# A change to a kernel

A Trainium2 kernel in Tile. Each change is traced through the code before it is run; then its result is given, and at the end why.

## The inputs

From the reference program:

~~~python
D_MODEL = 1024
BATCH = 1
SEQ = 256
DEPTH = 2
N_HEADS = 16
HEAD_DIM = D_MODEL // N_HEADS
D_FF = 4 * D_MODEL
N_A_LAYERS = DEPTH // 2
N_B_LAYERS = DEPTH - N_A_LAYERS
MOBA_BLOCK = 256
MOBA_TOPK = 3
MOBA_Q_CHUNK = 16
FOX_Q_BLOCK = 128
RMS_EPS = 1e-6
NEG_INF = -1e30
DEPTH_2 = 1
EXPAND = 2
D_MIX = EXPAND * D_MODEL
D_SSD = D_MIX // 2
D_MLA = D_MIX - D_SSD
SSD_HEAD_DIM = 64
SSD_HEADS = D_SSD // SSD_HEAD_DIM
SSD_GROUPS = 2
SSD_HPG = SSD_HEADS // SSD_GROUPS
SSD_STATE = 128
CONV_WIDTH = 4
CHUNK = 128
MLA_HEADS = 8
QK_NOPE = 64
QK_ROPE = 32
QK_DIM = QK_NOPE + QK_ROPE
V_HEAD = D_MLA // MLA_HEADS
Q_LORA = 384
KV_LORA = 256
ROPE_THETA = 10000.0
Q_BLOCK = 128
D_FF_2 = 2816
N_MOD = 9
EPS = 1e-6
D_CONV = D_SSD + 2 * SSD_GROUPS * SSD_STATE
IN_WIDTHS = (D_SSD, D_SSD, SSD_GROUPS * SSD_STATE, SSD_GROUPS * SSD_STATE,
             SSD_HEADS, Q_LORA, KV_LORA, QK_ROPE)
D_IN_PROJ = sum(IN_WIDTHS)
IN_SPLITS = tuple(int(v) for v in np.cumsum(IN_WIDTHS)[:-1])
def setup_inputs(seed=0):
    out = dict(first_inputs(seed))
    for name, value in second_inputs(seed + 1).items():
        if name != "x":
            out[name + "_2"] = value
    return out
def setup_inputs(seed=0):
    import zlib
    import numpy as np
    out = dict(_drawn_inputs(seed))
    spreads = {}
    factors = {'attn_norm': 8.0,
     'kv_norm': 8.0,
     'mlp_norm': 3.275,
     'final_norm': 2.708,
     'conv_b_2': 7.442,
     'd_skip_2': 7.442,
     'ssd_norm_w_2': 3.302,
     'q_norm_w_2': 8.0,
     'kv_norm_w_2': 3.142,
     'mla_norm_w_2': 3.257,
     'norm_ffn2_2': 3.438}
    for name, (base, spread) in spreads.items():
        noise = np.random.default_rng([zlib.crc32(name.encode()), seed]).standard_normal(out[name].shape)
        drawn = base * np.exp(spread * noise) if base else spread * noise
        out[name] = __import__('jax').numpy.asarray(drawn.astype(out[name].dtype))
    for name, factor in factors.items():
        out[name] = (out[name] * factor).astype(out[name].dtype)
    return out
~~~

## The kernel

This version passes the check below. Parts that the changes do not touch are left out, as marked.

~~~python
import math
from contextlib import ExitStack
import concourse.bass as bass
import concourse.tile as tile
from concourse import mybir
from concourse._compat import with_exitstack
from concourse.bass_isa import ReduceOp
F32 = mybir.dt.float32
F32R = mybir.dt.float32r
I32 = mybir.dt.int32
AF = mybir.ActivationFunctionType
OP = mybir.AluOpType
AX = mybir.AxisListType
S = 256
D = 1024
H = 16
NEG = -1e30
EPS = 1e-6
TP = 128
F2 = 2816
D_CONV = 1536
INV_FREQ = [10000.0 ** (-i / 16.0) for i in range(16)]
@with_exitstack
def kernel_body(ctx: ExitStack, tc: tile.TileContext, a: dict, out: bass.AP):
    nc = tc.nc
    PE, ACT, DVE, POOL = nc.tensor, nc.scalar, nc.vector, nc.gpsimd
    def pool(name, bufs, **kw):
        return ctx.enter_context(tc.tile_pool(name=name, bufs=bufs, **kw))
    WB, RB = 5, 5
    const = pool("const", 1)
    rawp = pool("rawp", RB)
    whp = pool("whp", WB)
    res = pool("res", 1)
    b4 = pool("b4", 5)
    s2 = pool("s2", 3)
    adap = pool("adap", 2)
    tiny = pool("tiny", 18)
    trp = pool("trp", 4)
    cbp = pool("cbp", 3)
    dram = pool("dram", 1, space=bass.MemoryType.DRAM)
    psa = pool("psa", 4, space=bass.MemoryType.PSUM)
    psm = pool("psm", 4, space=bass.MemoryType.PSUM)
    ctx.enter_context(tc.manual_schedule())
    def acc_ps(shape=(TP, 512)):
        return psa.tile(list(shape), F32, tag="acc", name="acc")
    def mm_ps(shape=(TP, 512)):
        return psm.tile(list(shape), F32, tag="mm", name="mm")
    BUFS = {"x": 4, "q": 12, "m": 10, "ra": 3, "rb": 6, "pr": 3, "pT": 4, "gm": 3, "rr": 1}
    def sb(tag, shape=(TP, 512), dt=F32, name=None):
        return s2.tile(list(shape), dt, tag=tag, name=name or tag, bufs=BUFS[tag])
    def big(shape=(TP, D), name="b", dt=F32):
        return b4.tile(list(shape), dt, tag="b", name=name)
    def tt(shape, name="t", dt=F32):
        return tiny.tile(list(shape), dt, tag="t", name=name)
    def f(ap):
        return ap.bitcast(F32)
    def tok(t):
        return slice(t * TP, (t + 1) * TP)
    def cols(s):
        return slice(s * 512, (s + 1) * 512)
    sides = []
    def start(gen):
        s = [gen, 1]
        sides.append(s)
        return s
    def advance(s):
        try:
            s[1] = next(s[0]) or 1
        except StopIteration:
            sides.remove(s)
    def tick():
        for s in list(sides):
            s[1] -= 1
            if s[1] <= 0:
                advance(s)
    def finish(*some):
        while any(s in sides for s in some):
            for s in some:
                if s in sides:
                    advance(s)
    def after_all(*some):
        while any(s in sides for s in some):
            yield 1
    plan = []
    ready = {}
    at = {"dma": 0, "prep": 0, "live": 0}
# ... lines 87 to 104 left out
    def load_ahead(most=RB):
        while at["dma"] < min(len(plan), at["prep"] + most):
            e = plan[at["dma"]]
            if e[0] is None:
                j, half, kk = e[1:]
                raw = rawp.tile([TP, 2, 512], F32, tag="raw", name="raw")
                src = a["w_ada_2"][0, kk * 256:(kk + 1) * 256, j * D + half * 512:j * D + half * 512 + 512]
            else:
                w, r, m, c0, n = e[:5]
                raw = rawp.tile([TP, m, n], F32, tag="raw", name="raw")
# ... lines 115 to 123 left out
    def prepare():
        i = at["prep"]
        raw, e = ready.pop(i), plan[i]
# ... lines 127 to 131 left out
        if e[6]:
            ready[i] = []
            for k in range(m):
                hi, lo = pair("q", (TP, n))
                ACT.copy(hi, raw[:, k])
                DVE.tensor_tensor(lo, raw[:, k], f(hi), op=OP.subtract)
                ready[i].append((hi, lo))
# ... lines 139 to 141 left out
        else:
            hi = whp.tile([TP, m, n], F32R, tag="wh", name="wh")
            lo = whp.tile([TP, m, n], F32R, tag="wl", name="wl")
        if gain is None:
            ACT.copy(hi, raw)
            (POOL if i in on_pool else DVE).tensor_tensor(lo, raw, f(hi), op=OP.subtract)
        else:
# ... lines 149 to 169 left out
    def done(i):
        ready.pop(i)
        if not (plan[i][6] or plan[i][7]):
            at["live"] -= 1
    def by_t(xT, t):
        return [(x[0][:, j, tok(t)], x[1][:, j, tok(t)]) for x in xT for j in range(4)]
    def part(p, xs, ws, first, last):
        for n, ((xh, xl), (wh, wl)) in enumerate(zip(xs, ws)):
            PE.matmul(p, lhsT=xh, rhs=wh, start=first and n == 0, stop=False)
            PE.matmul(p, lhsT=xh, rhs=wl, start=False, stop=False)
            PE.matmul(p, lhsT=xl, rhs=wh, start=False, stop=last and n == len(ws) - 1)
    def by_token(idx, xs, ps, first=True, last=True, token_first=False, after=None, before=None):
        at_k = [sum(plan[i][2] for i in idx[:n]) for n in range(len(idx))]
        order = [(n, t) for t in range(2) for n in range(len(idx))] if token_first else \
            [(n, t) for n in range(len(idx)) for t in range(2)]
        for n, t in order:
# ... lines 186 to 190 left out
            if t == 1:
                done(idx[n])
            if after is not None and n == len(idx) - 1:
                after(t)
            tick()
    def by_feature(idx, xT, ps, before=None):
# ... lines 197 to 213 left out
    def pair(tag, shape=(TP, 512)):
        return sb(tag, shape, F32R, tag + "h"), sb(tag, shape, F32R, tag + "l")
    def split(hi, lo, src):
        ACT.copy(hi, src)
        DVE.tensor_tensor(lo, src, f(hi), op=OP.subtract)
    def transposed_into(hi, lo, blocks):
        p = mm_ps((TP, len(blocks), TP))
        for j, b in enumerate(blocks):
            PE.transpose(p[:, j, :], b, ident)
        split(hi, lo, p)
    def blocks(x, n=4):
        return [x[:, k * TP:(k + 1) * TP] for k in range(n)]
    def transposed(bl, tag):
        hi, lo = pair(tag, (TP, len(bl), TP))
        transposed_into(hi, lo, bl)
        return [(hi[:, j, :], lo[:, j, :]) for j in range(len(bl))]
    def new_xT():
        return [pair("x", (TP, 4, S)) for _ in range(2)]
    def into_xT(xT, t, s, bl):
        if not xT:
            xT += new_xT()
        hi, lo = xT[s]
        transposed_into(hi[:, :, tok(t)], lo[:, :, tok(t)], bl)
    def hidden_part(q):
        hi, lo = pair("m", (TP, 2, S))
        split(hi, lo, q)
        return [(hi[:, j, :], lo[:, j, :]) for j in range(2)]
    def by_block(hT):
        return lambda t: [(x[:, tok(t)], y[:, tok(t)]) for x, y in hT]
    def square_sum(ss, i, x, n):
        junk = sb("ra", name="junk")
        ACT.activation(out=junk[:, 0:x.shape[1]], in_=x, func=AF.Square, scale=n ** -0.5, accum_out=ss[:, i:i + 1])
    def mean_square(parts, n, eps=EPS):
        ss = tt((TP, 2), "ss")
        for i, x in enumerate(parts):
            square_sum(ss, i, x, n)
        return total(ss, len(parts), eps)
    def total(ss, n, eps):
        v = tt((TP, 1), "v")
        if n == 2:
            POOL.tensor_scalar(v, ss[:, 0:1], ss[:, 1:2], eps, op0=OP.add, op1=OP.add)
        else:
            POOL.tensor_scalar(v, ss[:, 0:1], eps, None, op0=OP.add)
        return v
    def rsqrt(v):
        y = tt((TP, 1), "y")
        POOL.tensor_tensor(y, v, minus_half, op=OP.pow)
        return y
    def warm(func):
        ACT.activation(out=tt((TP, 1), "warm"), in_=minus_half, func=func)
    def halves(x):
        return [x[:, 0:512], x[:, 512:1024]]
    def row_bc(src, n, dst, queue=None):
        (queue or nc.gpsimd).dma_start(dst, src.unsqueeze(0).to_broadcast([TP, n]))
        return dst
# ... lines 269 to 282 left out
    ident = const.tile([TP, TP], F32)
    POOL.memset(ident, 0.0)
    POOL.affine_select(out=ident, in_=ident, pattern=[[-1, TP]], compare_op=OP.not_equal,
                       fill=1.0, base=0, channel_multiplier=1)
    minus_half = const.tile([TP, 1], F32)
    POOL.memset(minus_half, -0.5)
    h = [res.tile([TP, D], F32, name=f"h{t}") for t in range(2)]
    def columns(n, parts, queue):
        rows = sb("ra", (TP, TP), name="rows")
        r = 0
        for src in parts:
            m = src.shape[0]
            queue.dma_start(rows[r:r + m, :], src)
            r += m
        c = const.tile([TP, n], F32, name=f"cols{n}")
        p = mm_ps((TP, n))
        PE.transpose(p, rows[0:n, :], ident[0:n, 0:n])
        DVE.tensor_copy(c, p)
        return c
    def col_list(c, i, n):
        return [c[:, i + k:i + k + 1] for k in range(n)]
    def keep_warm(n):
        p = mm_ps((TP, TP))
        for _ in range(n):
            PE.transpose(p, ident, ident)
# ... lines 308 to 311 left out
    cols1 = const.tile([TP, 24], F32)
    cols2 = const.tile([TP, 89], F32)
    g_mlp = [col_list(cols1, 0, 8), col_list(cols1, 8, 8)]
    g_kv = col_list(cols1, 16, 8)
    def plan_attention(qkv, w_o):
        ids = {}
        for g in range(2):
            for n in ((2, 0, 1) if g == 0 else (0, 1, 2)):
                w, c0, gain = qkv[n]
                ids["qkv"[n], g] = slab(w, 0, 8, c0 + g * 512, 512, gain)
        for g in range(2):
            for s in range(2):
                ids["o", g, s] = slab(w_o, g * 512, 4, s * 512, 512)
        return ids
    def first_slabs(w, c0, n):
        return slab(w, 0, 6, c0, n, m=2, early=3)
    def plan_hidden(ups, w_down, cuts, rate, after=0, ahead=None, following=None):
        up, down = [], []
        for j in range(len(cuts) + 1):
# ... lines 331 to 344 left out
    MLP_CUTS = [(j * 512, 512) for j in range(8)]
    FFN_CUTS = [(0, 512), (2560, 256)] + [(j * 512, 512) for j in range(1, 5)]
# ... lines 347 to 356 left out
    X = {"dt": first["X"] + slab(w_in, 6 * TP, 2, 2560, 400), "ckv": slab(w_in, 0, 8, 2960, 288, m=2),
# ... lines 358 to 379 left out
    ones = const.tile([TP, TP], F32)
    POOL.memset(ones, 1.0)
    upper = const.tile([TP, TP], F32)
    POOL.affine_select(out=upper, in_=ones, pattern=[[1, TP]], compare_op=OP.is_ge,
                       fill=0.0, base=0, channel_multiplier=-1)
    after = const.tile([TP, TP], F32)
    POOL.affine_select(out=after, in_=ones, pattern=[[-1, TP]], compare_op=OP.is_gt,
                       fill=0.0, base=0, channel_multiplier=1)
    dist = const.tile([TP, S], F32)
    POOL.iota(dist, pattern=[[-1, S]], base=TP, channel_multiplier=1, allow_small_or_imprecise_dtypes=True)
    POOL.affine_select(out=dist, in_=dist, pattern=[[-1, S]], compare_op=OP.is_ge, fill=1e32,
                       base=TP, channel_multiplier=1)
    mask = const.tile([TP, S], F32)
    POOL.memset(mask, 0.0)
    POOL.affine_select(out=mask, in_=mask, pattern=[[-1, S]], compare_op=OP.is_ge, fill=NEG,
                       base=TP, channel_multiplier=1)
    ada = {}
    def ada_begin(n):
        acc = adap.tile([TP, 512], F32, tag="ada", name="ada")
        for q in range(2):
            i = 2 * n + q
            ACT.mul(acc[:, q * 256:(q + 1) * 256], b_ada, ident[:, i:i + 1])
        return acc
    def ada_step(raw, j, half, kk):
        n = 2 * j + half
        if kk == 0:
            if half == 0:
                ada[j] = dram.tile([1, D], F32, name=f"mod{j}")
# ... lines 408 to 422 left out
    def modulation(j):
        m = big(name="mod")
        nc.sync.dma_start(m, ada[j].to_broadcast([TP, D]))
        def gain():
            for s in range(2):
                g = row_bc(norm2[j // 3][cols(s)], 512, sb("rb", name="gn"), nc.sync)
                yield 6
                DVE.scalar_tensor_tensor(out=m[:, cols(s)], in0=m[:, cols(s)], scalar=1.0, in1=g,
                                         op0=OP.add, op1=OP.mult)
        if j % 3 == 1:
            start(gain())
        return m
    BY_HALF = (0, 0), (1, 0), (0, 1), (1, 1)
    PACE = [(3, 1, 3, 3, 8), (2, 1, 2, 4, 1), (3, 2, 3, 6, 2)]
    def attention(halves_, scores, biased, values, put, ready_v=lambda: True, pace=None, give=None):
        sc, pT = {}, {}
        spacing, waits = pace[0], pace[1:]
# ... lines 440 to 443 left out
            pr = sb("pr", (TP, nh, (t + 1) * TP))
# ... lines 445 to 460 left out
            o = sb("pT", (TP, nh * (t + 1), TP))
# ... lines 462 to 472 left out
        def weigh(i, o_T, rs):
            t, nh = halves_[i][:2]
            vs = values(i)
            o = mm_ps((TP, nh, vs[0][0].shape[1]))
            for j in range(nh):
                for kb in range(t + 1):
                    PE.matmul(o[:, j, :], lhsT=o_T[:, j * (t + 1) + kb, :], rhs=vs[j][kb], start=kb == 0, stop=kb == t)
            put(i, o, rs)
# ... lines 481 to 499 left out
    HALVES = [(0, 4, 0, 0), (0, 4, 0, 1), (1, 2, 0, 0), (1, 2, 0, 1), (1, 2, 4, 0), (1, 2, 4, 1)]
    def heads_attention(g, q, k, v, bias, mixT):
        mix = [None, None]
        def head(i, j):
            return HALVES[i][2] + HALVES[i][3] + 2 * j
        def scores(i):
# ... lines 506 to 517 left out
            return {i: got[0], i + 1: got[1]}
        def biased(i, pr, sc):
            t, nh = HALVES[i][:2]
            if bias is None:
# ... lines 522 to 528 left out
            for j in range(nh):
                hd = 8 * g + head(i, j)
                DVE.scalar_tensor_tensor(out=pr[:, j, :], in0=sc[:, j, :], scalar=bias["query"][:, t, hd:hd + 1], in1=mk,
                                         op0=OP.add, op1=OP.add)
        def give(i, pT):
            t, nh, h0, _ = HALVES[i]
            o = mm_ps((TP, nh, TP))
# ... lines 536 to 547 left out
        def run():
            yield 3
            yield from attention(HALVES, scores, biased, None, None, lambda: len(v) == 2, PACE[g], give)
# ... lines 551 to 553 left out
        def before(t, k):
            finish(chains[t][k // 4])
# ... lines 556 to 563 left out
                y = sb("ra", (TP, TP), name="rstdb")
# ... lines 565 to 570 left out
            r = sb("rr", (TP, S), name="rrow")
# ... lines 572 to 578 left out
            def before0(t, k):
                if g == 0:
                    before(t, k)
                    if t == 1 and second:
                        second.pop()()
                    if t == 1 and k == 4:
                        rt.append(start(roots(ps, v)))
                        if layer == 1:
                            start_bias()
            by_token(ids["v", g], lambda t: by_t(xT, t), ps, before=before0,
                     after=lambda t: g and evacuate(t, ps, v))
        def evacuate(t, ps, v):
            o = sb("q", name="vtok")
            ACT.mul(o, ps[t], rstd[t])
            v.append(o)
        def queries(n, g, before=()):
            ps = [acc_ps((TP, 2, S)) for _ in range(2)]
            by_feature(ids[n, g], xT, ps)
            finish(*before)
            got = []
            for p in ps:
                o = sb("q", (TP, 2, S), name=n + "T")
                DVE.scalar_tensor_tensor(out=o, in0=p, scalar=0.125 if n == "q" else 1.0,
                                         in1=rrow[0].unsqueeze(1).to_broadcast([TP, 2, S]), op0=OP.mult, op1=OP.mult)
                got.append(o)
            return got
# ... lines 605 to 609 left out
        def start_bias():
            fb.append(start(forget_bias(xT, rstd, bias)))
# ... lines 612 to 623 left out
        def last_mix(t):
            while len(mixT[1][t]) < 4:
                advance(chain1)
            return mixT[1][t]
        def update(t, s):
            DVE.tensor_tensor(h[t][:, cols(s)], acc[t][s], h[t][:, cols(s)], op=OP.add)
            next_chain(t, s)
        token_first([ids["o", 1, s] for s in range(2)], last_mix, acc, False, update, BY_HALF)
    def one_tile(ids, xs, acc, s):
        def products(t):
            n = 0
            for i in ids:
                ws = take(i)
                part(acc[t][s], xs(t)[n:n + len(ws)], ws, False, False)
                n += len(ws)
                if t == 1:
                    done(i)
                tick()
        products(0)
        return lambda: products(1)
# ... lines 644 to 685 left out
        def square(t, s):
            yield 2
            square_sum(ss[t], s, h[t][:, cols(s)], D)
            if s == 1:
                vs[t].append(total(ss[t], 2, EPS))
        def go(t, s):
            chains[t][s] = start(chain(t, s))
        return chains, go
    def residual_chain(first=False):
        xT, vs = [], [[], []]
        chains, go = raw_chain(xT, [None, None], vs, first)
        return xT, vs, chains, go
# ... lines 698 to 724 left out
            def before(k):
                if j == 0:
                    finish(chains[0][k // 4], chains[1][k // 4])
# ... lines 728 to 734 left out
                r = sb("ra", (TP, 2, S), name="relu")
                ACT.activation(out=r, in_=p, func=AF.Relu)
                q = sb("rb", (TP, 2, S), name="sq")
# ... lines 738 to 740 left out
        def update(t, s, p):
            DVE.scalar_tensor_tensor(out=h[t][:, cols(s)], in0=p, scalar=r2[t], in1=h[t][:, cols(s)],
                                     op0=OP.mult, op1=OP.add)
            next_chain(t, s)
        hidden(plans, MLP_CUTS, up, update, order)
    def forget_bias(xT, rstd, bias):
# ... lines 747 to 753 left out
        fT = sb("ra", (H, S), name="fT")
# ... lines 755 to 770 left out
        lfn = sb("ra", (TP, 2, TP), name="lfn")
# ... lines 772 to 776 left out
        pT = mm_ps((TP, S))
        for t in range(2):
            PE.matmul(p[:, t, :], lhsT=upper, rhs=lf[:, t, :], start=True, stop=t == 0)
            PE.matmul(pT[:, tok(t)], lhsT=lfn[:, t, :], rhs=upper, start=True, stop=t == 0)
            if t == 1:
                PE.matmul(p[:, t, :], lhsT=ones, rhs=lf[:, 0, :], start=False, stop=True)
                PE.matmul(pT[:, tok(t)], lhsT=lfn[:, 0, :], rhs=ones, start=False, stop=True)
        bias["query"] = c = const.tile([TP, 2, H], F32, name="c")
        ACT.copy(c, p)
        bias["key"] = k = const.tile([TP, S], F32R, name="ck")
        ACT.copy(k, pT)
        for i in (32, 96):
            DVE.tensor_tensor(k[i:i + 32], pT[i:i + 32], f(k[i:i + 32]), op=OP.subtract)
    const_tiles = {n: const.tile([TP, H], F32, name=n) for n in ("bf_bc", "dtb_bc", "a_bc", "ds_bc")}
    bf_bc, dtb_bc, a_bc, ds_bc = const_tiles.values()
    c_act = const.tile([TP, 8], F32)
    b_ada = const.tile([TP, 256], F32)
    sin = const.tile([TP, 2, 16], F32)
    cos = const.tile([TP, 2, 16], F32)
    wf = [const.tile([TP, 8, H], F32R, name=n) for n in ("wfh", "wfl")]
    def fill_columns(c, parts):
        rows = sb("rb", (TP, TP), name="rows")
        r = 0
        for src in parts:
            m = src.shape[0]
            nc.gpsimd.dma_start(rows[r:r + m, :], src)
            r += m
        yield 12
        p = mm_ps((TP, r))
        PE.transpose(p, rows[0:r, :], ident[0:r, 0:r])
        DVE.tensor_copy(c, p)
    head_of = []
    def heads_of():
        e = tt((TP, H), "e")
        POOL.tensor_tensor(e, ident[:, 0:H], ident[:, 32:32 + H], op=OP.add)
        for i in (64, 96):
            POOL.tensor_tensor(e, e, ident[:, i:i + H], op=OP.add)
        for g in range(2):
            x = big((TP, 8, TP), "of", F32R)
            POOL.tensor_copy(x, e[:, 8 * g:8 * g + 8].unsqueeze(2).to_broadcast([TP, 8, TP]))
            head_of.append(x)
    def setup():
        yield 8
        yield from fill_columns(cols1, [a["mlp_norm"].rearrange("l (k p) -> (l k) p", p=TP),
                                        a["kv_norm"].rearrange("(k p) -> k p", p=TP)])
        raw = sb("rb", (TP, 8, H), name="wf")
        nc.gpsimd.dma_start(raw, a["w_f"].rearrange("(k p) f -> p k f", p=TP))
        for n, t in (("b_f", bf_bc), ("dt_bias_2", dtb_bc), ("a_log_2", a_bc), ("d_skip_2", ds_bc)):
            row_bc(a[n] if n == "b_f" else a[n][0], H, t)
        POOL.tensor_tensor(raw, raw, cols1[:, 16:24].unsqueeze(2).to_broadcast([TP, 8, H]), op=OP.mult)
        POOL.tensor_copy(wf[0], raw)
        POOL.tensor_tensor(wf[1], raw, f(wf[0]), op=OP.subtract)
    def setup2():
# ... lines 830 to 844 left out
        turns = tt((TP, 2, 16), "turns")
        DVE.tensor_tensor(ang, pos.unsqueeze(2).to_broadcast([TP, 2, 16]),
                          freq.unsqueeze(1).to_broadcast([TP, 2, 16]), op=OP.mult)
        DVE.tensor_scalar(turns, ang, 1.0 / (2 * math.pi), 12582912.0, op0=OP.mult, op1=OP.add)
        DVE.tensor_scalar(turns, turns, 12582912.0, None, op0=OP.subtract)
# ... lines 850 to 860 left out
    def modulated(xT, t, src, ys, r, shift):
        for s in range(2):
            DVE.scalar_tensor_tensor(out=ys[s], in0=src[s], scalar=r, in1=shift[:, cols(s)], op0=OP.mult, op1=OP.add)
        yield 8 if t else 4
        into_xT(xT, t, 0, blocks(ys[0]))
        yield 1
        into_xT(xT, t, 1, blocks(ys[1]))
    def add_gated(acc, t, c, gate):
        y = sb("ra", (TP, c.stop - c.start), name="gated")
        DVE.tensor_tensor(y, acc, gate[:, c], op=OP.mult)
        DVE.tensor_tensor(h[t][:, c], h[t][:, c], y, op=OP.add)
    def norm_chain(shift, gain):
        xT, ss, ys, chains = [], [None, None], [[], []], [None, None]
        def part(t, s):
            if s == 0:
                ss[t] = tt((TP, 2), "ss")
            square_sum(ss[t], s, h[t][:, cols(s)], D)
            y = sb("rb", name="hn")
            DVE.tensor_tensor(y, h[t][:, cols(s)], gain[:, cols(s)], op=OP.mult)
            ys[t].append(y)
            if s == 1:
                yield 1
                r = rsqrt(total(ss[t], 2, EPS))
                yield from modulated(xT, t, ys[t], ys[t], r, shift)
        def go(t, s):
            chains[t] = start(part(t, s))
        return xT, chains, go
    def two_norms_chain(fin, shift, gain):
        xT, ss, su, u, chains = [], [None, None], [None, None], [[], []], [None, None]
        def part(t, s):
            if s == 0:
                ss[t], su[t] = tt((TP, 2), "ss"), tt((TP, 2), "su")
            y = sb("rb", name="u")
            DVE.tensor_tensor(y, h[t][:, cols(s)], fin[:, cols(s)], op=OP.mult)
            square_sum(ss[t], s, h[t][:, cols(s)], D)
# ... lines 896 to 898 left out
            if s == 1:
# ... lines 900 to 903 left out
                DVE.scalar_tensor_tensor(out=w, in0=v, scalar=EPS, in1=w, op0=OP.mult, op1=OP.add)
                rr, r = rsqrt(w), rsqrt(v)
                yield from modulated(xT, t, halves(h[t]), [sb("rb", name="hn") for _ in range(2)], rr, shift)
                start(residual(t, r))
        def residual(t, r):
            yield 1
            for s in range(2):
                DVE.tensor_scalar(h[t][:, cols(s)], u[t][s], r, None, op0=OP.mult)
        def go(t, s):
            chains[t] = start(part(t, s))
        return xT, chains, go
    def ready_tokens(chains):
        def before(t, k):
            finish(chains[t])
            if t == 1:
                hold.clear()
        return before
    def ffn(plans, xT, chains, gate, next_chain, between, tail=None):
        pending = []
        def first_up(ids):
            parts = [pair("m", (TP, 2, S)) for _ in range(2)]
            sg = []
            def gates(t):
                x = sb("ra", name="sg")
                ACT.activation(out=x, in_=ps[t], func=AF.Silu)
                sg.append(x)
            def chain(t, q):
                yield 4
                for i, (hi, lo) in enumerate(parts):
                    transposed_into(hi[:, :, tok(t)], lo[:, :, tok(t)], blocks(q)[2 * i:2 * i + 2])
            def products(t):
                q = sb("rb", name="gu")
                DVE.tensor_tensor(q, sg[t], ps[t], op=OP.mult)
                pending.append(start(chain(t, q)))
            ps = [mm_ps() for _ in range(2)]
            by_token(ids[0], lambda t: by_t(xT, t), ps, token_first=True,
                     before=ready_tokens(chains), after=gates)
            ps = [mm_ps() for _ in range(2)]
            by_token(ids[1], lambda t: by_t(xT, t), ps, token_first=True, after=products)
            return [(hi[:, j, :], lo[:, j, :]) for hi, lo in parts for j in range(2)]
        def up(j, ids):
# ... lines 945 to 951 left out
            for p in ps:
                x = sb("ra", (TP, 2, S), name="sg")
                ACT.activation(out=x, in_=p, func=AF.Silu)
                sg.append(x)
            if j == len(FFN_CUTS) - 1:
                warm(AF.Exp)
            ps = [mm_ps((TP, 2, S)) for _ in range(n // S)]
            by_feature(ids[1], xT, ps)
            finish(*pending)
            hT = []
            for x, p in zip(sg, ps):
                q = sb("rb", (TP, 2, S), name="gu")
                DVE.tensor_tensor(q, x, p, op=OP.mult)
                hT += hidden_part(q)
            return hT
        def update(t, s, p):
            add_gated(p, t, cols(s), gate() if callable(gate) else gate)
            next_chain(t, s)
        hidden(plans, FFN_CUTS, up, update, None, tail)
    def rope(dst, src, t, n):
        c, s = (x[:, t, :].unsqueeze(1).to_broadcast([TP, n, 16]) for x in (cos, sin))
        u1, u2 = src[:, :, 0:16], src[:, :, 16:32]
        m = [trp.tile([TP, n, 16], F32, tag="tr", name="tr") for _ in range(4)]
        for o, u, w in ((m[0], u1, c), (m[1], u2, s), (m[2], u2, c), (m[3], u1, s)):
            DVE.tensor_tensor(o, u, w, op=OP.mult)
        DVE.tensor_tensor(dst[:, :, 0:16], m[0], m[1], op=OP.subtract)
        DVE.tensor_tensor(dst[:, :, 16:32], m[2], m[3], op=OP.add)
    def head_T(x, name):
        p = mm_ps((TP, 4, TP))
        for i in range(4):
            PE.transpose(p[0:96, i, :], x[:, i, :], ident)
        o = sb("q", (TP, 4, TP), name=name)
        ACT.copy(o[0:96], p[0:96])
        return o
    def mixer(xT, chains, gate, next_chain, between):
        kern = [col_list(cols2, w * 12, 12) for w in range(4)]
        kbias = col_list(cols2, 48, 12)
        dtr = keep.tile([TP, 2, H], F32, name="dtr")
        dt = keep.tile([TP, 2, H], F32, name="dt")
        dA = keep.tile([TP, 2, H], F32, name="dA")
        decay = keep.tile([TP, H], F32, name="decay")
        ea = keep.tile([TP, H], F32, name="ea")
        kr = [keep.tile([TP, 32], F32, name=f"kr{t}") for t in range(2)]
        cqT, ckT, rq, rk = [[], []], [[], []], [None, None], [None, None]
        latent = []
        def steps():
            e = tt((TP, 2, H), "dte")
            DVE.scalar_tensor_tensor(out=e, in0=dtr, scalar=-1.0, in1=dtr, op0=OP.mult, op1=OP.min)
            ACT.activation(out=e, in_=e, func=AF.Exp)
            yield 4
            l1 = log1p_of(e, (TP, 2, H))
            DVE.scalar_tensor_tensor(out=dt, in0=dtr, scalar=0.0, in1=l1, op0=OP.max, op1=OP.add)
            DVE.scalar_tensor_tensor(out=dA, in0=dt, scalar=-1.0, in1=a_bc.unsqueeze(1).to_broadcast([TP, 2, H]),
                                     op0=OP.mult, op1=OP.mult)
            yield 8
            p = mm_ps((TP, 2, H))
            PE.matmul(p[:, 0, :], lhsT=after, rhs=dA[:, 0, :], start=True, stop=True)
            PE.matmul(p[:, 1, :], lhsT=upper, rhs=dA[:, 1, :], start=True, stop=True)
            ACT.activation(out=decay, in_=p[:, 0, :], func=AF.Exp)
            ACT.activation(out=ea, in_=p[:, 1, :], func=AF.Exp)
        def latent_chain(x, n, dst, r, t, eps_n):
            ss = tt((TP, 2), "ss")
            square_sum(ss, 0, x[:, 0:eps_n], eps_n)
            yield 4
            v = tt((TP, 1), "v")
            POOL.tensor_scalar(v, ss[:, 0:1], EPS, 96.0 if r is rq else 1.0, op0=OP.add, op1=OP.mult)
            r[t] = rsqrt(v)
            dst[t] += transposed(blocks(x, n), "m")
        def queries(t):
            DVE.tensor_tensor(dtr[:, t, :], ps1[t][:, 0:H], dtb_bc, op=OP.add)
            x = sb("rb", (TP, 384), name="cq")
            ACT.copy(x, ps1[t][:, H:400])
            latent.append(start(latent_chain(x, 3, cqT, rq, t, 384)))
            if t == 1:
                latent.append(start(steps()))
        def keys(t):
            x = sb("rb", (TP, 288), name="ckv")
            ACT.copy(x, ps2[t])
            latent.append(start(latent_chain(x, 2, ckT, rk, t, 256)))
            rope(kr[t].unsqueeze(1), x[:, 256:288].unsqueeze(1), t, 1)
        xs = lambda t: by_t(xT, t)
        ps1 = [acc_ps((TP, 400)) for _ in range(2)]
        by_token(X["dt"], xs, ps1, token_first=True, before=ready_tokens(chains), after=queries)
        ps2 = [acc_ps((TP, 288)) for _ in range(2)]
        by_token(X["ckv"], xs, ps2, after=keys)
        def conv(ps, c0, dsts):
            for i, (p, y) in enumerate(zip(ps, dsts)):
                for c in range(2):
                    cc = c0 + 2 * i + c
                    ACT.activation(out=y[:, c, :], in_=p[:, c, :], func=AF.Identity, scale=kern[3][cc], bias=kbias[cc])
                for c in range(2):
# ... lines 1043 to 1047 left out
                    yield 1
                th = sb("ra", (TP, 2, S), name="th")
                ACT.activation(out=th, in_=y, func=AF.Tanh)
                DVE.scalar_tensor_tensor(out=y, in0=th, scalar=1.0, in1=y, op0=OP.add, op1=OP.mult)
# ... lines 1052 to 1054 left out
        def by_head(x):
            return x.rearrange("p (h d) -> p h d", d=64)
        def inputs(g, ps):
            xf = [sb("rb", (TP, 2, S), name="xf") for _ in range(2)]
            yield from conv(ps, 4 * g, xf)
            yield 3
            for t in range(2):
# ... lines 1062 to 1064 left out
                x, y = sb("m", name="xs"), sb("m", name="xdt")
                ACT.copy(x, p.rearrange("p a b -> p (a b)"))
                for o, w in ((y, dt[:, t, 8 * g:8 * g + 8]), (x, ds_bc[:, 8 * g:8 * g + 8])):
                    POOL.tensor_tensor(by_head(o), by_head(x), w.unsqueeze(2).to_broadcast([TP, 8, 64]), op=OP.mult)
                xs_tok[t][g], xdt[t][g] = x, y
                yield 1
# ... lines 1071 to 1076 left out
        def query_heads(x, t):
            rope(x[:, :, 64:96], x[:, :, 64:96], t, 4)
            yield 5
            qT[t].append(head_T(x, "qT"))
        def key_heads(x, t):
            POOL.tensor_copy(x[:, :, 64:96], kr[t].unsqueeze(1).to_broadcast([TP, 4, 32]))
            yield 1
            kT[t].append(head_T(x, "kT"))
        for hf in range(2):
            ps = [mm_ps((TP, 4, 96)) for _ in range(2)]
            def q_out(t):
                x = sb("rb", (TP, 4, 96), name="qtok")
                ACT.mul(x, ps[t], rq[t])
                heads.append(start(query_heads(x, t)))
            by_token(X["uq", hf], lambda t: cqT[t], [p.rearrange("p a b -> p (a b)") for p in ps], after=q_out)
            ktok = [sb("rb", (TP, 4, 96), name="ktok") for _ in range(2)]
            vt = [sb("q", (TP, 4, TP), name="vt") for _ in range(2)]
            for q in range(2):
                ps = [mm_ps((TP, 2, 192)) for _ in range(2)]
                def kv_out(t):
                    ACT.mul(ktok[t][:, 2 * q:2 * q + 2, 0:64], ps[t][:, :, 0:64], rk[t])
                    ACT.mul(vt[t][:, 2 * q:2 * q + 2, :], ps[t][:, :, 64:192], rk[t])
                    if q == 1:
                        heads.append(start(key_heads(ktok[t], t)))
                        v[t].append(vt[t])
                by_token(X["ukv", hf, q], lambda t: ckT[t], [p.rearrange("p a b -> p (a b)") for p in ps],
                         after=kv_out)
        halves_ = [(0, 4, 0), (0, 4, 4)] + [(1, 2, g) for g in range(0, 8, 2)]
        ym = [big(name="ym") for _ in range(2)]
        ymT, yT = [[], []], [[], []]
        def scores(i):
            t, nh, g = halves_[i]
            p = mm_ps((TP, nh, (t + 1) * TP))
            for j in range(nh):
                hf, hd = divmod(g + j, 4)
                for kb in range(t + 1):
                    PE.matmul(p[:, j, tok(kb)], lhsT=qT[t][hf][0:96, hd, :], rhs=kT[kb][hf][0:96, hd, :],
                              start=True, stop=True)
            return {i: p}
        def biased(i, pr, sc):
            t, nh, g = halves_[i]
            mk = (mask[:, TP:S] if t == 0 else mask).unsqueeze(1).to_broadcast([TP, nh, (t + 1) * TP])
            DVE.tensor_tensor(pr, sc, mk, op=OP.add)
        def values(i):
            t, nh, g = halves_[i]
            return [[v[kb][(g + j) // 4][:, (g + j) % 4, :] for kb in range(t + 1)] for j in range(nh)]
        ss = [tt((TP, 2), "ss") for _ in range(2)]
        norms = []
        def put(i, o, rs):
            t, nh, g = halves_[i]
            DVE.tensor_tensor(ym[t][:, g * TP:(g + nh) * TP].rearrange("p (h d) -> p h d", d=TP), o,
                              rs.unsqueeze(2).to_broadcast([TP, nh, TP]), op=OP.mult)
            if (g + nh) % 4 == 0:
                norms.append(start(latent_norm(t, g // 4)))
# ... lines 1131 to 1137 left out
            yield 2
            for i in range(2):
                ACT.mul(ym[t][:, cols(i)], ym[t][:, cols(i)], r)
            for i in range(2):
                yield 3
                ymT[t] += transposed(blocks(ym[t][:, cols(i)]), "q")
        def latent_attention():
            yield from after_all(*heads)
            yield from attention(halves_, scores, biased, values, put, pace=PACE[2])
        conv_bc = start(conv(ps_bc, 8, [bT, cT]))
        ps = [acc_ps((TP, 2, S)) for _ in range(2)]
        mla = start(latent_attention())
        by_feature(X["xs", 0], xT, ps)
        in0 = start(inputs(0, ps))
        ps = [acc_ps((TP, 2, S)) for _ in range(2)]
        by_feature(X["xs", 1], xT, ps)
        def ssd(g):
            hs = slice(8 * g, 8 * g + 8)
            p = mm_ps((TP, TP))
            PE.transpose(p, bT[:, g, 0:TP], ident)
            bt = cbp.tile([TP, TP], F32, tag="cb", name="bt")
            ACT.copy(bt, p)
            xd = sb("rb", name="xdd")
            POOL.tensor_tensor(by_head(xd), by_head(xdt[0][g]), decay[:, hs].unsqueeze(2).to_broadcast([TP, 8, 64]),
                               op=OP.mult)
            cb = []
            for t in range(2):
                p = mm_ps((TP, TP))
                PE.matmul(p, lhsT=bT[:, g, tok(t)], rhs=cT[:, g, tok(t)], start=True, stop=True)
                x = cbp.tile([TP, TP], F32, tag="cb", name="cb")
                DVE.tensor_tensor(x, p, upper, op=OP.mult)
                cb.append(x)
            units = [(t, b) for t in range(2) for b in range(2)]
            ms = {}
            prev = None
            for s in range(len(units) + 2):
                if s < len(units):
                    t, b = units[s]
                    h0 = 8 * g + 4 * b
                    m = sb("gm", (TP, 4, TP))
                    POOL.tensor_tensor(m, after.unsqueeze(1).to_broadcast([TP, 4, TP]),
                                       dA[:, t, h0:h0 + 4].unsqueeze(2).to_broadcast([TP, 4, TP]), op=OP.mult)
                    ms[s] = m
                if s >= 2:
                    t, b = units[s - 2]
                    m, y = ms.pop(s - 2), xs_tok[t][g]
                    p = mm_ps((TP, 256))
                    for i in range(4):
                        c0 = (4 * b + i) * 64
                        PE.matmul(p[:, i * 64:(i + 1) * 64], lhsT=m[:, i, :], rhs=xdt[t][g][:, c0:c0 + 64],
                                  start=True, stop=True)
                    DVE.tensor_tensor(y[:, b * 256:(b + 1) * 256], y[:, b * 256:(b + 1) * 256], p, op=OP.add)
                if 1 <= s <= len(units):
                    t, b = units[s - 1]
                    m = ms[s - 1]
                    p = mm_ps((TP, 4, TP))
                    for i in range(4):
                        PE.matmul(p[:, i, :], lhsT=m[:, i, :], rhs=upper, start=True, stop=True)
                    ACT.activation(out=m, in_=p, func=AF.Exp)
                    DVE.tensor_tensor(m, m, cb[t].unsqueeze(1).to_broadcast([TP, 4, TP]), op=OP.mult)
                if s == 1:
                    p = mm_ps()
                    PE.matmul(p, lhsT=bt, rhs=xd, start=True, stop=True)
                    prev = sb("rb", name="prev")
                    ACT.copy(prev, p)
                if s == 3:
                    p = mm_ps()
                    PE.matmul(p, lhsT=cT[:, g, tok(1)], rhs=prev, start=True, stop=True)
                    yo = sb("ra", (TP, 8, 64), name="yo")
                    DVE.tensor_tensor(yo, by_head(p), ea[:, hs].unsqueeze(2).to_broadcast([TP, 8, 64]), op=OP.mult)
                    y = xs_tok[1][g]
                    DVE.tensor_tensor(y, y, yo.rearrange("p h d -> p (h d)"), op=OP.add)
                yield 2
        def gated(g, sz):
            for t in range(2):
                y = xs_tok[t][g]
                DVE.scalar_tensor_tensor(out=y, in0=sz[t], scalar=0.5, in1=y, op0=OP.mult, op1=OP.mult)
            ss = [tt((TP, 2), "ss") for _ in range(2)]
            for t in range(2):
                square_sum(ss[t], 0, xs_tok[t][g], 512)
            yield 2
            r = [rsqrt(total(ss[t], 1, EPS)) for t in range(2)]
            yield 3
            for t in range(2):
                y = xs_tok[t][g]
                DVE.tensor_scalar(y, y, r[t], None, op0=OP.mult)
            yield 2
            for t in range(2):
                yT[t] += transposed(blocks(xs_tok[t][g]), "m")
                yield 3
        def state_space(g, sz, *before):
            yield from after_all(*before)
            yield from ssd(g)
            while len(sz) < 2:
                yield 1
            if g == 1:
                warm(AF.Silu)
            yield from gated(g, sz)
# ... lines 1236 to 1239 left out
        for g in range(2):
            psz = [acc_ps() for _ in range(2)]
            def z_out(t):
                finish(mla)
                th = sb("ra", name="th")
                ACT.activation(out=th, in_=psz[t], func=AF.Tanh, scale=0.5)
                y = sb("pT", name="sz")
                DVE.scalar_tensor_tensor(out=y, in0=th, scalar=1.0, in1=psz[t], op0=OP.add, op1=OP.mult)
                sz[g].append(y)
            by_token(X["z", g], xs, psz, after=z_out)
            if g == 0:
                finish(in1)
# ... lines 1252 to 1266 left out
        def update(t, s):
            add_gated(acc[t][s], t, cols(s), gate)
            next_chain(t, s)
        def last_part(t):
            while len(yT[t]) < 8:
                advance(ssd1)
            return yT[t][4:8]
        token_first([X["out", 3, s] for s in range(2)], last_part, acc, False, update, rest=rest)
    for x, picks in ((A0["o", 0, 1], (0, 1)), (A0["o", 1, 1], (0, 1)), (A1["o", 0, 1], (0, 1)),
# ... lines 1276 to 1279 left out
        on_pool.update(x[n] for n in picks)
    keep = const
    squares = []
    xT, vs, chains, go = residual_chain(True)
    for t in range(2):
        for s in range(2):
            go(t, s)
    hold.append(True)
    midway.append(lambda: finish(chains[0][0]))
    second.append(lambda: (hold.clear(), start(setup())))
# ... lines 1290 to 1294 left out
    def ahead0(j):
        if j == 0:
            start(setup2())
        elif j == 5:
            heads_of()
# ... lines 1300 to 1304 left out
    def ahead1(j):
        if j in (3, 4, 5):
            mods[j - 3] = modulation(j - 3)
        elif j == 6:
            warm(AF.Silu)
            fin = row_bc(a["final_norm"], D, big(name="fin"))
            late["ffn1"] = two_norms_chain(fin, mods[0], mods[1])
    mlp(1, M1, cur[0], cur[1], cur[2], lambda t, s: late["ffn1"][2](t, s), ahead1, None)
    def ahead2(j):
        if j in (3, 4, 5):
            mods[j] = modulation(j)
        if j == 5:
            late["mix"] = norm_chain(mods[3], mods[4])
    ffn(F1, late["ffn1"][0], late["ffn1"][1], mods[2], lambda t, s: late["mix"][2](t, s), ahead2)
    def ahead3():
        mods.update((i, modulation(i)) for i in range(6, 8))
        late["ffn2"] = norm_chain(mods[6], mods[7])
    mixer(late["mix"][0], late["mix"][1], mods[5], lambda t, s: late["ffn2"][2](t, s), ahead3)
    def ahead4(j):
        if j == 4:
            mods[8] = modulation(8)
        elif j == 2:
            late["fin"] = row_bc(a["norm_final_2"], D, big(name="fin"))
# ... lines 1328 to 1344 left out
    def go_last(t, s, c=None):
        if (t, s) == (1, 1) and c is None:
            return
        if (t, s) not in z:
            z[t, s] = sb("rb", name="z")
        c0, n = c if c else (0, 512)
        hc = slice(s * 512 + c0, s * 512 + c0 + n)
# ... lines 1352 to 1372 left out
_INS = ['x', 'attn_norm', 'moba_w_qkv', 'fox_w_q', 'w_o', 'kv_norm', 'w_kv', 'w_f', 'b_f', 'mlp_norm',
# ... lines 1374 to 1378 left out
_OUTS = [((1, 256, 1024), 'float32')]
def kernel(**inputs):
# ... lines 1381 to 1387 left out
    for name in _INS:
        a = _np.ascontiguousarray(inputs[name])
        arrays[f"in_{name}_dram"] = a
        args[name] = nc.dram_tensor(f"in_{name}_dram", a.shape, _mybir.dt.from_np(a.dtype), kind="ExternalInput").ap()
    outs = []
    for i, (shape, dtype) in enumerate(_OUTS):
        dt = _mybir.dt.from_np(_np.dtype(dtype))
        outs.append(nc.dram_tensor(f"out_{i}_dram", shape, dt, kind="ExternalOutput").ap())
# ... lines 1396 to 1401 left out
~~~

## The check

Each version is built for the chip and then run in the instruction-level simulator with its race detector on. The run must end, and the outputs must be finite and agree with the reference within bounds. A version can fail by a data race, a semaphore race, a deadlock, NaN or inf, wrong values, a read of memory that it has not written, or a refusal by the build. The simulator fills memory that was never written with NaN and refuses most reads of bytes that still belong to an earlier tile. Tile gives a tile its slot at its first write; tiles of one tag take their slots in the order in which the code first writes them, while other ready work may be reordered; a deadlock over slots is found when the kernel is built.

## Change 1, to the kernel above

~~~diff
--- before.py
+++ after.py
@@ -45,7 +45,7 @@
         return psa.tile(list(shape), F32, tag="acc", name="acc")
     def mm_ps(shape=(TP, 512)):
         return psm.tile(list(shape), F32, tag="mm", name="mm")
-    BUFS = {"x": 4, "q": 12, "m": 10, "ra": 3, "rb": 6, "pr": 3, "pT": 4, "gm": 3, "rr": 1}
+    BUFS = {"x": 4, "q": 12, "m": 10, "ra": 3, "rb": 6, "pr": 3, "pT": 4, "gm": 1, "gx": 2, "rr": 1}
     def sb(tag, shape=(TP, 512), dt=F32, name=None):
         return s2.tile(list(shape), dt, tag=tag, name=name or tag, bufs=BUFS[tag])
     def big(shape=(TP, D), name="b", dt=F32):
@@ -989,6 +989,8 @@
         dtr = keep.tile([TP, 2, H], F32, name="dtr")
         dt = keep.tile([TP, 2, H], F32, name="dt")
         dA = keep.tile([TP, 2, H], F32, name="dA")
+        dAp = [keep.tile([TP, 2, H], F32R, name=f"dA{x}") for x in "hl"]
+        after_r = keep.tile([TP, TP], F32R, name="after_r")
         decay = keep.tile([TP, H], F32, name="decay")
         ea = keep.tile([TP, H], F32, name="ea")
         kr = [keep.tile([TP, 32], F32, name=f"kr{t}") for t in range(2)]
@@ -1003,6 +1005,8 @@
             DVE.scalar_tensor_tensor(out=dt, in0=dtr, scalar=0.0, in1=l1, op0=OP.max, op1=OP.add)
             DVE.scalar_tensor_tensor(out=dA, in0=dt, scalar=-1.0, in1=a_bc.unsqueeze(1).to_broadcast([TP, 2, H]),
                                      op0=OP.mult, op1=OP.mult)
+            split(*dAp, dA)
+            ACT.copy(after_r, after)
             yield 8
             p = mm_ps((TP, 2, H))
             PE.matmul(p[:, 0, :], lhsT=after, rhs=dA[:, 0, :], start=True, stop=True)
@@ -1171,13 +1175,6 @@
             ms = {}
             prev = None
             for s in range(len(units) + 2):
-                if s < len(units):
-                    t, b = units[s]
-                    h0 = 8 * g + 4 * b
-                    m = sb("gm", (TP, 4, TP))
-                    POOL.tensor_tensor(m, after.unsqueeze(1).to_broadcast([TP, 4, TP]),
-                                       dA[:, t, h0:h0 + 4].unsqueeze(2).to_broadcast([TP, 4, TP]), op=OP.mult)
-                    ms[s] = m
                 if s >= 2:
                     t, b = units[s - 2]
                     m, y = ms.pop(s - 2), xs_tok[t][g]
@@ -1189,12 +1186,19 @@
                     DVE.tensor_tensor(y[:, b * 256:(b + 1) * 256], y[:, b * 256:(b + 1) * 256], p, op=OP.add)
                 if 1 <= s <= len(units):
                     t, b = units[s - 1]
-                    m = ms[s - 1]
                     p = mm_ps((TP, 4, TP))
-                    for i in range(4):
-                        PE.matmul(p[:, i, :], lhsT=m[:, i, :], rhs=upper, start=True, stop=True)
+                    for i, m in enumerate(ms[s - 1]):
+                        PE.matmul(p, lhsT=after_r, rhs=m, start=i == 0, stop=i == 1)
+                    m = ms[s - 1] = sb("gm", (TP, 4, TP))
                     ACT.activation(out=m, in_=p, func=AF.Exp)
                     DVE.tensor_tensor(m, m, cb[t].unsqueeze(1).to_broadcast([TP, 4, TP]), op=OP.mult)
+                if s < len(units):
+                    t, b = units[s]
+                    h0 = 8 * g + 4 * b
+                    ms[s] = [sb("gx", (TP, 4, TP), F32R) for _ in range(2)]
+                    for m, d in zip(ms[s], dAp):
+                        POOL.tensor_tensor(m, upper.unsqueeze(1).to_broadcast([TP, 4, TP]),
+                                           f(d)[:, t, h0:h0 + 4].unsqueeze(2).to_broadcast([TP, 4, TP]), op=OP.mult)
                 if s == 1:
                     p = mm_ps()
                     PE.matmul(p, lhsT=bt, rhs=xd, start=True, stop=True)
~~~

### Trace

1. The hunks in order.
 - `BUFS`: "gm" goes from 3 slots to 1, and a new tag "gx" has 2. A `(TP, 4, TP)` tile is 2048 bytes per partition.
 - `mixer` head: two F32R tiles `dAh` and `dAl`, `(TP, 2, 16)`, 128 bytes each, and `after_r`, `(TP, TP)` F32R, 512 bytes, all in `keep`.
 - `steps`: `split(*dAp, dA)` and `ACT.copy(after_r, after)` are added behind the write of `dA`.
 - `ssd`: the block that built `m = after * dA` at the top of the trip goes.
 - `ssd`: four matmuls into `p[:, i, :]` become two into the whole of `p`. The exp goes to a fresh "gm" tile. A build of two "gx" tiles stands after it.

2. Does the algebra hold? `after` keeps 1 where p - c > 0, and `upper` keeps 1 where c - p >= 0. A matmul gives `lhsT.T @ rhs`.
 - Old: p[j, i, c] = sum over k of after[k,j]·dA_i[k]·upper[k,c], so dA summed over j < k <= c.
 - New: lhsT is `after_r`, and rhs is upper[k,c]·d_i[k], with d first hi and then lo.
 - The three factors are the same, with dA moved to the other operand. Row j and column (i, c) are unchanged, so the mask `cb[t]` and the later use `lhsT=m[:, i, :]` still match.

3. Is precision lost to F32R? `split` writes hi by `ACT.copy(hi, src)` and lo by `DVE.tensor_tensor(lo, src, f(hi), op=OP.subtract)`. Multiplying either by the 0 or 1 of `upper` keeps it as it is, and `after_r` holds only 0 and 1. The two matmuls add hi and lo in fp32 in PSUM. The missing cross terms of a three-product split would need a low part of `after`, which is zero. Closed by `ACT.copy(after_r, after)`.

4. PSUM. `p = mm_ps((TP, 4, TP))` is 512 fp32, 2048 bytes, one bank. Each matmul has 512 moving columns, within the one-bank limit that the Trainium skill gives in its PSUM page. `start=i == 0, stop=i == 1`: i=0 starts and overwrites all 512 columns, and i=1 adds hi and lo in those same columns. No `yield` falls between them, so no other group enters this tile. The exp on ACT reads p after both, by the tile dependency.

5. Trips by hand, with four units and s = 0..5.
 - s=0: the first two conditions are false. `ms[0]` becomes two gx tiles, which take both slots.
 - s=1: PE reads the two tiles of `ms[0]`. `ms[0]` is rebound to gm tile G0, which ACT and DVE write. Then `ms[1]` asks for two gx tiles, whose first POOL writes wait for the two matmuls just issued.
 - s=2: `ms.pop(0)` gives G0, and the four y matmuls read it. Then PE reads `ms[1]`, and G1 is requested. Its first write, the exp, waits for G0's y matmuls, issued earlier in the trip.
 - s=4: pops `ms[2]`, a gm tile rebound at s=3; reads `ms[3]` from gx; writes G3; no build follows.
 - s=5: pops G3 and ends.
 No key is popped while it is still a list, because the rebind at trip s stands before the pop of that key at s+1.

6. Can one gm slot or two gx slots form a cycle? G1's exp needs p, which needs the gx tiles of POOL, and G0's readers. G0's readers need G0, written one trip earlier, and `xdt`. All of these were issued earlier. The gx writes at s need the PE reads of `ms[s-1]`, also earlier and dependent on older POOL work. Every wait points backwards, so one group's `ssd` has no cycle.

7. Could `ssd(0)` and `ssd(1)` interleave, with G alive across `yield 2`? The lines that start them are left out. `state_space` begins with `yield from after_all(*before)`. The tag "cb" has 3 slots, and one `ssd` fills them with `bt` and two `cb` tiles, with `cb[1]` read up to s=4. An interleaved second `ssd` would request its `bt` and `cb` while those live. The old gm pattern also held three tiles at a time in one `ssd`. The printed sizes therefore fit groups in series, and the suspicion gets no support from printed code.

8. Are the new sources written first? `dA` is written by DVE directly above `split`; hi comes from ACT, lo from DVE, and `after_r` from ACT, all before `yield 8`. `decay` is written after that yield, and `ssd` reads `decay` before its first gx build. A trace in which `decay` is written before its use thus has `dAp` and `after_r` written too. `after` itself comes from `POOL.affine_select` at the start. The reads through `f(d)` are of the same tiles, in the way `split` itself reads hi. Cross-engine waits are made by the dependencies on these tiles.

9. Names. The two tiles take the names "dAh" and "dAl", distinct from "dA", as `kr0` and `kr1` are distinct. With one buffer per tag, the two do not share a slot. In `ssd`, `m` is rebound in the loops, but `m = ms[s - 1] = sb("gm", ...)` comes before the exp, and the pop block sets its own `m`.

10. Operand legality. Both matmul operands are F32R, so there is no mixture with F32. POOL reads only SBUF (`upper`, `dAp`) and writes F32R to SBUF, as `POOL.tensor_tensor(wf[1], raw, f(wf[0]), ...)` does in dtype and engine. The rhs has one partition dim and two free dims, contiguous, over 128 partitions. `ACT.copy` to F32R is the form of `split`. The ACT neighbours are Exp calls; the ScalarE page says copy is in every table set.

11. Space in bytes per partition. s2 keeps its sum: 3 x 2048 before, 1 x 2048 + 2 x 2048 now. Growth is 128 + 128 + 512 = 768. The printed pools, taking raw, wh and wl at 4096 each: rawp 20480, whp 40960, res 8192, b4 20480, s2 101376, adap 4096, tiny 2304, trp 1024, cbp 1536, const about 9064. Sum about 209512, with growth 210280, against about 208 KiB. About 2.5 KiB remain for padding and const tiles in left-out lines. Slab widths there are partly unseen, so the total is an estimate; it shows no overflow.

12. Removed block. Its POOL write and its waits on gm go with it. `ms[s]` is still set in each trip with s < 4, only later. POOL now does two multiplies per unit, which changes time alone.

13. Weighing. No fault was found on any printed line. The riskiest access is the exp into the single gm slot while the previous unit's tile is read. It closes on the y matmuls `lhsT=m[:, i, :]`, which stand above the new `sb("gm", ...)` in the same trip. What remains is the unseen start of the two groups and the thin space margin. The forecast is a pass.

Verdict before the run: it passes the check (chance of passing: 86 in 100).

### Result

The version passed the check. It also gave the right result on a Trainium2 chip.

## Why change 1 passed

A near version deadlocked:

~~~text
DeadlockException: Deadlock detected!
Tile dAp_8822 (needed by I-9019, InstTensorTensor from kernel.py::218) is waiting for a slot of tag 'dAp' (without tag= or offset=, a tile's tag is its name) of pool 'const' (bufs=1); all of that tag's slots are held by dAp_8821.
Tile raw_9043 (needed by I-9044, InstDMACopy from kernel.py::118) is waiting for a slot of tag 'raw' (without tag= or offset=, a tile's tag is its name) of pool 'rawp' (bufs=5); all of that tag's slots are held by raw_8902, raw_8908, raw_8955, raw_8973, raw_9025.
If the tiles on a line above must be live at the same time, raise bufs= for their tag or give some of them another tag.
[cut]
~~~

From that version to this one:

~~~diff
--- before.py
+++ after.py
@@ -990,5 +990,5 @@
         dt = keep.tile([TP, 2, H], F32, name="dt")
         dA = keep.tile([TP, 2, H], F32, name="dA")
-        dAp = [keep.tile([TP, 2, H], F32R, name="dAp") for _ in range(2)]
+        dAp = [keep.tile([TP, 2, H], F32R, name=f"dA{x}") for x in "hl"]
         after_r = keep.tile([TP, TP], F32R, name="after_r")
         decay = keep.tile([TP, H], F32, name="decay")
~~~

The place that could most easily have broken is the storage of the two halves of `dA`. `keep = const`, and `const = pool("const", 1)` gives each tag one slot. The message states the rule: without `tag=` or `offset=` a tile's tag is its name.

The passing line, `name=f"dA{x}") for x in "hl"`, yields two names, `dAh` and `dAl`, hence two tags with a slot each. The near version gave both tiles the name `dAp`. There `split(*dAp, dA)` writes the high half first, which takes the only slot, and the subtract that writes the low half needs a second. The message says this: `dAp_8822`, needed by the InstTensorTensor I-9019, waits while `dAp_8821` holds the slot. The high half cannot be released, since that subtract reads it through `f(hi)` and `ssd` later multiplies both halves in `zip(ms[s], dAp)`. The stalled `raw` tile is likely a consequence.

In the new pipeline, one "gm" slot suffices because the y matmuls that read the old tile are issued above `m = ms[s - 1] = sb("gm", (TP, 4, TP))`. Two "gx" slots suffice because the matmuls on `ms[s - 1]` stand above the next build. The factors are regrouped exactly, with hi and lo summed in PSUM.

The trace in hindsight. The forecast was right. Step 9 decided the place where the near version failed: distinct names, one slot each. Steps 5 and 6 closed the slots of "gm" and "gx", and step 2 the algebra. Step 11 adds up: its listed terms make 209512, and with 768 they make 210280, which leaves about 2,500 bytes of about 212,800. Its thin margin is still an estimate, since it rests on assumed slab sizes and leaves out the tiles of unprinted lines. Step 7 left the start of the two groups open, since those lines are left out; the result settles that this build has no deadlock and no space refusal. The chip run settles that the F32R path gives the right result there.

To carry over. When a change adds several tiles without `tag=`, `offset=` or `bufs=` of their own that live together in a pool with `bufs=1`, check that each has its own name, because Tile then uses the name as the tag and a repeated name shares the single slot.
